# A change to a kernel

A Trainium2 kernel in Tile. Each change is traced through the code before it is run; then its result is given, and at the end why.

## The inputs

From the reference program:

~~~python
D_MODEL = 1024
BATCH = 1
SEQ = 1024
DEPTH = 1
CHUNK = 64
PLE_DIM = 256
ROPE_THETA = 10000.0
NORM_EPS = 1e-6
GLA_HEADS = 4
GLA_WIDTH = D_MODEL // 2
GLA_DK = GLA_WIDTH // 2 // GLA_HEADS
GLA_DV = GLA_WIDTH // GLA_HEADS
GLA_GATE_RANK = 16
GLA_GATE_NORM = 16.0
DIFF_HEADS = 4
DIFF_WIDTH = D_MODEL - GLA_WIDTH
DIFF_DV = DIFF_WIDTH // DIFF_HEADS
DIFF_DQK = DIFF_DV // 2
Q_BLOCK = 128
D_FF = 256 * ((8 * D_MODEL // 3 + 255) // 256)
CONV_W = 3
IN_SIZES = (GLA_HEADS * GLA_DK, GLA_HEADS * GLA_DK, GLA_WIDTH, GLA_WIDTH, GLA_GATE_RANK,
            DIFF_WIDTH, DIFF_WIDTH, DIFF_WIDTH)
IN_COLS = sum(IN_SIZES)
kernel_name = "hymba_gla_diffattn_convffn_ple"
_first_inputs = setup_inputs
_narrow_inputs = setup_inputs
~~~

The reference program's inputs, by name, type and shape:

~~~text
x: float32 [1, 1024, 1024]
p: float32 [1, 1, 1024, 256]
positions: int32 [1, 1024]
norm_mix: float32 [1, 1024]
w_in: float32 [1, 1024, 3088]
w_a_up: float32 [1, 16, 256]
b_a: float32 [1, 256]
gla_norm: float32 [1, 512]
lam_q1: float32 [1, 64]
lam_k1: float32 [1, 64]
lam_q2: float32 [1, 64]
lam_k2: float32 [1, 64]
diff_norm: float32 [1, 512]
w_out: float32 [1, 1024, 1024]
norm_ffn: float32 [1, 1024]
w_up: float32 [1, 1024, 5632]
conv_w: float32 [1, 3, 5632]
conv_b: float32 [1, 5632]
w_down: float32 [1, 2816, 1024]
norm_ple: float32 [1, 1024]
w_ple_gate: float32 [1, 1024, 1024]
w_ple_proj: float32 [1, 256, 1024]
norm_final: float32 [1024]
~~~

## The kernel

This version passes the check below. Parts that the changes do not touch are left out, as marked.

~~~python
import heapq
from contextlib import ExitStack
import concourse.bass as bass
import concourse.tile as tile
from concourse import mybir
from concourse.masks import make_identity
from concourse._compat import with_exitstack
F32 = mybir.dt.float32
F32R = mybir.dt.float32r
I32 = mybir.dt.int32
BF16 = mybir.dt.bfloat16
AF = mybir.ActivationFunctionType
ALU = mybir.AluOpType
AX = mybir.AxisListType
PSUM = bass.MemoryType.PSUM
P = 128
# ... lines 17 to 23 stand in the diff
GLO = (0, 1)
M03 = 2
LATE = 1
EARLY = 5
PSC = 4
LASTQ = 6
WOD = 16.0
WOS = 2
SQA = 0
FILL_END = 4
ROWS = 6
PRI = [1, 2, 1, 4, 3, 2, 1, 1]
DEL = [1.5, 5.0, 4.0, 2.6]
LOW = ['wo2', 'pp', 'wpp']
T = 1024
D = 1024
KB = D // P
HALF = 512
# ... lines 42 to 44 left out
DFF = 2816
NJ = DFF // P
# ... lines 47 to 60 left out
class Line:
    def __init__(self):
        self.now, self.n = 0.0, 0
        self.free = {"A": 0.0, "V": 0.0, "G": 0.0}
        self.todo = {"A": [], "V": [], "G": []}
        self.done, self.held, self.alias = {}, {}, {}
    def op(self, eng, cols, fn, prio=2, after=(), delay=0.0, key=None):
        self.n += 1
        key = key or self.n
        o = [eng, 0.07 + cols * {"A": 0.00087, "V": 0.00104, "G": 0.0023}[eng], fn, prio, list(after), self.now + delay, key]
        self.place(o)
        return key
# ... lines 73 to 96 left out
    def mark(self, key, t):
        self.done[key] = t
        for o in self.held.pop(key, []):
            self.place(o)
    def step(self, cost):
        self.now += cost
        while self.next(self.now):
            pass
    def need(self, *keys):
        for key in keys:
            while key not in self.done:
                if not self.next(1e9):
                    raise ValueError(key)
            self.now = max(self.now, self.done[key] + 0.1)
@with_exitstack
def kernel_body(ctx: ExitStack, tc: tile.TileContext, a, out, dbg=None):
    nc = tc.nc
    act, dve, pool, pe, sp = nc.scalar, nc.vector, nc.gpsimd, nc.tensor, nc.sync
    def mm(o, l, r, start, stop):
        return pe.matmul(o, l, r, start=start, stop=stop)
    def mm3(o, lh, ll, rh, rl, start, stop):
        mm(o, lh, rh, start, False)
        mm(o, lh, rl, False, False)
        mm(o, ll, rh, False, stop)
    def split(raw, hi, lo, lo_eng=None):
        act.copy(hi, raw)
        (lo_eng or dve).tensor_sub(lo, raw, hi.bitcast(F32))
    cst = ctx.enter_context(tc.tile_pool(name="cst", bufs=1))
    dram = ctx.enter_context(tc.tile_pool(name="dram", bufs=1, space=bass.MemoryType.DRAM))
    wp = ctx.enter_context(tc.tile_pool(name="wp", bufs=2))
    xu = ctx.enter_context(tc.tile_pool(name="xu", bufs=16))
    sm = ctx.enter_context(tc.tile_pool(name="sm", bufs=3))
    def ctile(shape, dt=F32, name="c"):
        wcnt[0] += 1
        return wp.tile(shape, dt, name=f"{name}{wcnt[0]}", tag="c", bufs=2)
# ... lines 132 to 134 left out
    ones_d = ones_r.bitcast(F32)
# ... lines 136 to 151 left out
    def after(ins):
# ... lines 153 to 157 left out
    wcnt = [0]
    def xt(shape, dt=F32R):
        wcnt[0] += 1
        return xu.tile(shape, dt, name=f"xt{wcnt[0]}", tag="xu")
    def raw_tile(src, shape):
        t = wp.tile(shape, F32, name=f"raw{wcnt[0]}", tag="raw")
# ... lines 164 to 166 left out
    def load_w(src, shape, lo_eng=None, new=None):
        raw = raw_tile(src, shape)
        n = wcnt[0]
        if new is None:
            hi = wp.tile(shape, F32R, name=f"wh{n}", tag="w", bufs=8)
            lo = wp.tile(shape, F32R, name=f"wl{n}", tag="w", bufs=8)
        else:
            hi, lo = new(0), new(1)
# ... lines 175 to 180 left out
    pp_d = dram.tile([2, 4, P, 2, HALF], F32, name="pp_d")
# ... lines 182 to 184 left out
    with ExitStack() as ph:
        r1 = ph.enter_context(tc.tile_pool(name="r1", bufs=1, side="right"))
        pd = ph.enter_context(tc.tile_pool(name="pd", bufs=2, space=PSUM))
        pm = ph.enter_context(tc.tile_pool(name="pm", bufs=1, space=PSUM))
        pn = ph.enter_context(tc.tile_pool(name="pn", bufs=1, space=PSUM))
        rstd = cst.tile([P, T], F32, name="rstd")
# ... lines 191 to 213 left out
        with tc.tile_pool(name="st", bufs=1, side="right") as st:
# ... lines 215 to 228 left out
            for h in range(2):
                acc = st.tile([P, HALF], F32, name="acc", bufs=2)
                g_ps = [pb.tile([P, HALF], F32, name=f"gps{i}", tag="gv") for i in range(4)]
                for kp in range(4):
                    raw = st.tile([P, 2, HALF], F32, name="xraw", bufs=4)
                    if h == 0 and kp < FIRST:
                        wraw = wp.tile([P, 2, HALF], F32, name=f"wraw{kp}", tag="raw")
                        wcnt[0] += 1
                        hi, lo = (wp.tile([P, 2, HALF], F32R, name=f"{n}{wcnt[0]}", tag="w", bufs=8) for n in ("wh", "wl"))
# ... lines 238 to 261 left out
                    sq = st.tile([P, 2, HALF], F32, name="sq", bufs=2)
# ... lines 263 to 268 left out
                    if kp == 3:
                        ms = pm.tile([P, HALF], F32, name=f"ms{h}", tag="m")
# ... lines 271 to 327 left out
        with ExitStack() as gs:
# ... lines 329 to 365 left out
            S = [None, None]
# ... lines 367 to 409 left out
            def mix(h, hp, qf, qb, kf, kbt, kdT, dec):
# ... lines 411 to 415 left out
                    at = g.tile([P, 2, P], F32, name="at", bufs=2)
# ... lines 417 to 450 left out
                for e in range(2):
                    hd = 2 * hp + e
                    last = e == 1
                    sq = g.tile([P, HALF], F32, name="sb" if last else "gsq")
# ... lines 455 to 458 left out
                    ms = pm.tile([P, HALF], F32, name="gms", tag="m")
# ... lines 460 to 504 left out
        def yt(shape, dt=F32R):
            wcnt[0] += 1
            return yu.tile(shape, dt, name=f"yt{wcnt[0]}", tag="yu")
# ... lines 508 to 532 left out
        for hd in range(4):
            wg = load_fm(4 + hd)
            z = yt([P, T], F32)
            for h in range(2):
                cs = slice(h * HALF, (h + 1) * HALF)
                ps = fm(*wg, h)
                dve.tensor_mul(z[:, cs], ps, rstd[:, cs])
            with after(last_exp):
                last_silu = act.activation(z, z, AF.Silu)
            on = yt([P, T], F32)
            sp.dma_start(on, on_d[hd])
            dve.tensor_mul(on, on, z)
            if hd % 2 == 0:
                ogp = [[yt([P, 2, HALF]) for i in range(2)] for h in range(2)]
            for h in range(2):
                split(on[:, h * HALF:(h + 1) * HALF], ogp[h][0][:, hd % 2], ogp[h][1][:, hd % 2])
            og.append([[ogp[h][i][:, hd % 2] for i in range(2)] for h in range(2)])
        load_v(0)
        with after(last_silu):
            tab2 = act.preload_act_table_set(LN_EXP)
    pd = ctx.enter_context(tc.tile_pool(name="pd2", bufs=2, space=PSUM, reuse_waits="tile"))
    pt = ctx.enter_context(tc.tile_pool(name="pt", bufs=1, space=PSUM, reuse_waits="tile"))
    hs, U = [[], []], {}
    def hblk(h, fb):
        return hs[h][fb // 2][:, fb % 2]
    sqs = {}
    def proj2(h, sq_tile):
        hs_ = slice(h * HALF, (h + 1) * HALF)
        for q in range(4):
            hs[h].append((xt if h else yt)([P, 2, HALF], F32))
            sp.dma_start(hs[h][q], h1_d[h, q])
        for fb in range(KB):
            q, b = divmod(fb, 2)
            fs = slice(fb * P, (fb + 1) * P)
            if fb > 1:
                line.need(("h", h, fb - 2))
            ps = pd.tile([P, HALF], F32, name="psw2", tag="d")
            for k in range(4):
                mm3(ps, wo2[k][0][:, fs], wo2[k][1][:, fs], od[k][0][:, hs_], od[k][1][:, hs_], k == 0, k == 3)
                line.step(0.68)
                if k < 3:
                    yield
            def add(fb=fb, q=q, b=b, ps=ps):
                dve.tensor_add(hblk(h, fb), hblk(h, fb), ps)
                if b:
                    sp.dma_start(h2_d[h, q], hs[h][q])
# ... lines 579 to 585 stand in the diff
                if not (h and q == 3):
                    k_ = line.op("G", HALF, lambda q=q: pool.tensor_add(sqs[h, q][:, 0], sqs[h, q][:, 0], sqs[h, q][:, 1]),
                                 1, (k_,), key=("sq", h, 0) if q == 0 else None)
                    if q:
                        line.op("G", HALF, lambda q=q: pool.tensor_add(sqs[h, q][:, 0], sqs[h, q][:, 0], sqs[h, q - 1][:, 0]),
                                1, (k_, ("sq", h, q - 1)), key=("sq", h, q))
            yield
    def rooted(key, ms, rs, new):
        tmp = []
        def sqr():
            tmp.append(new())
            act.activation(tmp[0], rs, AF.Square)
        k_ = None
        for e, fn in (
                ("A", lambda: act.activation(rs, ms, AF.Ln, bias=epsc)),
                ("A", lambda: act.activation(rs, rs, AF.Exp, scale=-0.5)),
                ("A", sqr),
                ("V", lambda: dve.scalar_tensor_tensor(out=tmp[0], in0=ms, scalar=EPS, in1=tmp[0],
                                                       op0=ALU.add, op1=ALU.mult)),
                ("V", lambda: dve.scalar_tensor_tensor(out=rs, in0=tmp[0], scalar=3.0, in1=rs,
# ... lines 606 to 611 stand in the diff
    sched.enter_context(tc.manual_schedule(engines={pe.engine, act.engine, dve.engine}))
    with ExitStack() as ph:
        ap_ = ph.enter_context(tc.tile_pool(name="at1", bufs=1, side="right", reuse_waits="tile"))
        aq = ph.enter_context(tc.tile_pool(name="at2", bufs=1, side="right", reuse_waits="tile"))
        pS = ph.enter_context(tc.tile_pool(name="pS", bufs=2, space=PSUM, reuse_waits="tile"))
        po = ph.enter_context(tc.tile_pool(name="po2", bufs=1, space=PSUM, reuse_waits="tile"))
        nrow = ap_.tile([1, 2, 64], BF16, name="nrow")
# ... lines 619 to 628 stand in the diff
                sp.dma_start(raw, src)
            else:
                raw = raw_tile(src, shape)
            two = [lambda t: t[:, 0:HALF], lambda t: t[:, HALF:T]] if len(shape) == 2 else [lambda t: t[:, 0], lambda t: t[:, 1]]
            hl = []
            def do(f):
                if not hl:
                    hl.extend((new(shape), new(shape)))
                    store(*hl)
                act.copy(f(hl[0]), f(raw))
            for i, f in enumerate(two):
                mid = line.op("A", HALF, lambda f=f: do(f), prio, (wait,) if wait else (), delay + 0.5 * i)
                le, lo_ = ("G", pool) if key[0] in LOW else ("V", dve)
                line.op(le, HALF, lambda f=f: lo_.tensor_sub(f(hl[1]), f(raw), f(hl[0]).bitcast(F32)), prio, (mid,),
                        key=key if i else None)
        def diff_v_end(tb, ps):
# ... lines 645 to 652 left out
            def rest(i):
                nonlocal t
                if i == 0:
                    t = wp.tile([P, 2, HALF], F32R, name="dvt", tag="raw")
# ... lines 657 to 660 left out
                sp.dma_start(dv_d[i, tb, :, P:], t.bitcast(F32)[:, i, P:])
            a_ = line.op("A", P, lambda: first(0), 1)
            line.op("V", P, lambda: first(1), 1, (a_,), key=("v", tb))
            a_ = line.op("A", 384, lambda: rest(0), PRI[7] if tb > 5 else 1, delay=0.0 if tb < 6 else DEL[2])
            line.op("V", 384, lambda: rest(1), PRI[7] if tb > 5 else 1, (a_,), key=("e", tb))
        def score(w, hd, j, i, mp):
            qb = 2 * j + i
            W = (qb + 1) * P
            if mp == 0:
                w.append([sm.tile([P, 2], F32, name="ssum"), None])
# ... lines 671 to 695 left out
            k_ = line.op("V", W, lambda: dve.tensor_reduce(out=nb, in_=s[:, 0:W], op=ALU.max, axis=AX.X, negate=True), 2)
# ... lines 697 to 721 left out
            line.op("V", wid, lambda: dve.tensor_sub(tl[:, 0:wid], tp[:, 0:wid], th[:, 0:wid].bitcast(F32)), 0, (k_,),
                    key=("t", hd, j, kp))
# ... lines 724 to 740 left out
        def squares(hd, j, o):
            sq = ap_.tile([P, 256], F32, name="asq", tag="aon", bufs=4)
            osb = ap_.tile([P, 256], F32, name="osb", tag="aon", bufs=4)
            k_ = line.op("V", 256, lambda: dve.tensor_copy(osb, o), PRI[0], key=("o", hd, j))
# ... lines 745 to 763 left out
                    ("V", lambda: dve.scalar_tensor_tensor(out=sq, in0=ms, scalar=mlim, in1=sq,
                                                           op0=ALU.is_lt, op1=ALU.mult)),
                    ("A", lambda: act.activation(on, sq, AF.Square)),
                    ("V", lambda: dve.scalar_tensor_tensor(out=on, in0=ms, scalar=leps, in1=on,
                                                           op0=ALU.add, op1=ALU.mult)),
                    ("V", lambda: dve.scalar_tensor_tensor(out=sq, in0=on, scalar=3.0, in1=sq,
                                                           op0=ALU.subtract, op1=ALU.mult)),
# ... lines 771 to 773 left out
            line.op("V", 256, lambda: dve.tensor_sub(ol[:, oc], osb, oh[:, oc].bitcast(F32)), 3, (k_,), key=("n", hd, j))
            issued.add((hd, j))
        def load_part(h):
            load_split(a["w_ple_proj"][h], [P, 2, HALF], yt, DEL[0], lambda hi, lo: wpp.update({h: (hi, lo)}),
                       ("wpp", h), PRI[2], yt)
            load_split(a["pT"][h], [P, 2, HALF], yt, DEL[1], lambda hi, lo: pp.update({h: (hi, lo)}), ("pp", h), PRI[2],
                       wait=("wpp", h))
        def beside():
            wo = {}
            for tbs in ((0,), (1,), (2,), (3,), (4,), (5,), (6, 7)):
                line.need(*[("e", tb - 2) for tb in tbs if tb > 1])
                ps = [pd.tile([P, HALF], F32, name="pst", tag="d") for tb in tbs]
                for kb in range(KB):
                    for t_, tb in zip(ps, tbs):
                        tm(t_, dvw, tb, (kb,))
                        line.step(0.64)
                        if (tb, kb % 2) == (7, 1):
                            line.mark(("dvw", kb // 2), line.now)
# ... lines 792 to 794 left out
                        if tbs[0] == 6 and tb == 6 and kb % 2 == 0:
                            k = kb // 2
                            load_split(a["w_out"][k * P:(k + 1) * P, :], [P, D], wt, DEL[3],
                                       lambda hi, lo, k=k: wo.update({k: (hi, lo)}), ("wo", k), PRI[3], wait=("dvw", k))
                        if (kb, tb) != (KB - 1, tbs[-1]):
                            yield
                for t_, tb in zip(ps, tbs):
                    diff_v_end(tb, t_)
                yield
            line.need(*[("wo", k) for k in range(4)])
            for h in range(2):
                r = raw_tile(a["xT"][h, 0], [P, 2, HALF])
                for q in range(4):
                    for b in range(2):
                        fs = slice((2 * q + b) * P, (2 * q + b + 1) * P)
                        ps = pd.tile([P, HALF], F32, name="psw", tag="d")
                        for k in range(4):
                            mm3(ps, wo[k][0][:, fs], wo[k][1][:, fs], og[k][h][0], og[k][h][1], k == 0, k == 3)
                            line.step(0.64)
                            if k < 3:
                                yield
                        def add(h=h, q=q, b=b, ps=ps, r=r):
                            dve.tensor_add(r[:, b], r[:, b], ps)
                            if b:
                                sp.dma_start(h1_d[h, q], r)
                        line.op("V", 512, add, PRI[5], key=("w", h, q, b))
                        if b == 0 and q < 3:
                            if h and q == 0:
                                line.need(("pp", 0))
                            rn = raw_tile(a["xT"][h, q + 1], [P, 2, HALF])
                        yield
# ... lines 826 to 850 stand in the diff
            for _ in proj2(0, lambda q: aq.tile([P, 2, HALF], F32, name="sq3", tag=("p1024", "p1")[q % 2])):
                yield
        issued = set()
        more = beside()
        steps = [(hd, j) for hd in range(4) for j in range(4)]
        ws = [[] for _ in steps]
        def work(n, ahead):
            items = []
            if ahead < len(steps):
                hd, j = steps[ahead]
                for i in range(2):
                    for mp in range(2):
                        items.append(((2 * j + i + 1) * 0.107, lambda i=i, mp=mp: score(ws[ahead], hd, j, i, mp)))
# ... lines 864 to 870 left out
        def run(items):
            for _, f in items:
                f()
        def shares(items, weights):
            tot, acc, c, k = sum(x[0] for x in items), 0.0, 0.0, 0
            for wt in weights:
                acc += wt
                out_ = []
                while k < len(items) and (c + 0.5 * items[k][0] <= tot * acc / sum(weights) or acc >= sum(weights) - 1e-6):
                    c += items[k][0]
                    out_.append(items[k])
                    k += 1
                yield out_
# ... lines 884 to 888 left out
        run(work(FILL[0], 0))
        run(work(FILL[1], 1))
        last = None
        for n, (hd, j) in enumerate(steps):
# ... lines 893 to 901 left out
            if n == 12:
                for k in range(4):
                    load_split(a["w_out"][(4 + k) * P:(5 + k) * P, :], [P, D], wt, WOD + WOS * k,
                               lambda hi, lo, k=k: wo2.update({k: (hi, lo)}), ("wo2", k), 5, yt)
            parts = shares(work(FILL[n + 2], n + 2), SHARE + [1.5] * j)
# ... lines 907 to 925 left out
        for _ in more:
            pass
        line.need(("sq", 0, 3))
    ph = ctx.enter_context(ExitStack())
    fp = ph.enter_context(tc.tile_pool(name="fp", bufs=1, side="right", reuse_waits="tile"))
    cwt = fp.tile([P, 2 * NJ, 4], F32, name="cwt")
    sp.dma_start(cwt, a["conv"])
    dve.tensor_scalar(out=gfin, in0=gfin, scalar1=-0.5, scalar2=None, op0=ALU.mult)
    pu = tc.alloc_tile_pool(name="pu", bufs=5, space=PSUM, reuse_waits="tile")
    NP = 2
    def stile(shape=(P, T), dt=F32):
        wcnt[0] += 1
        return fp.tile(list(shape), dt, name=f"s{wcnt[0]}", tag="s", bufs=4)
# ... lines 939 to 947 stand in the diff
        def hi():
            hl.extend((new([P, 2, HALF]), new([P, 2, HALF])))
            act.copy(hl[0], src())
        k_ = line.op("A", T, hi, prio, after)
        line.op("V", T, lambda: dve.tensor_sub(hl[1], src(), hl[0].bitcast(F32)), prio, (k_,), key=(name, q))
    def scaled(h, q):
        k_ = None
        for b in range(2):
            fb = 2 * q + b
            k_ = line.op("V", HALF, lambda fb=fb: dve.scalar_tensor_tensor(
                out=hblk(h, fb), in0=hblk(h, fb), scalar=gffn[:, fb:fb + 1], in1=rstd[:, h * HALF:(h + 1) * HALF],
                op0=ALU.mult, op1=ALU.mult), 1, (("r", h),) + ((k_,) if k_ else ()), key=("x", h, q) if b else None)
    def sums():
        b11, b21, b12, b22 = hs[0][0:2], hs[0][2:4], hs[1][0:2], hs[1][2:4]
        t1 = {}
        for q in range(2):
            scaled(1, q)
            def sub(q=q):
                t1[q] = xt([P, 2, HALF], F32)
                dve.tensor_sub(t1[q], b12[q], b11[q])
            line.op("V", T, sub, 1, (("x", 1, q),), key=("t1", q))
            operand("T1", q, lambda q=q: t1[q], xt, (("t1", q),))
        for q in range(2):
            scaled(1, 2 + q)
            operand("B22", q, lambda q=q: b22[q], xt, (("x", 1, 2 + q),), 2)
        for q in range(2):
            line.op("V", T, lambda q=q: dve.tensor_sub(b12[q], b22[q], b12[q]), 3, (("t1", q), ("x", 1, 2 + q)), key=("t3", q))
            operand("T3", q, lambda q=q: b12[q], xt, (("t3", q), ("T1", 0), ("T1", 1)), 3)
        for q in range(2):
            line.op("V", T, lambda q=q: dve.tensor_add(b11[q], b12[q], b11[q]), 4, (("t3", q), ("B11", q)), key=("t2", q))
            operand("T2", q, lambda q=q: b11[q], xt, (("t2", q), *[(n, i) for n in ("B22", "T3") for i in range(2)]), 4)
        for q in range(2):
            line.op("V", T, lambda q=q: dve.tensor_sub(b21[q], b21[q], b11[q]), 5, (("t2", q), ("B21", q)), key=("t4", q))
# ... lines 981 to 1026 stand in the diff
    def bank(key):
        if len(last_read) >= 5:
            line.need(last_read[-5])
        last_read.append(key)
        return pu.tile([P, HALF], F32, name="psu", tag="u")
    def product(n, name, ps, more=False):
        w, c, u = PRODUCTS[name]
        line.need(("w", w, n))
        wh, wl = W[n][w]
        for kb in range(4):
            line.need((u, kb // 2))
            uh, ul = U[u][kb // 2]
            for l, r, i in ((wh, uh, 0), (wh, ul, 1), (wl, uh, 2)):
                pe.matmul(ps, l[:, c + kb], r[:, kb % 2], start=(kb, i) == (0, 0) and not more, stop=(kb, i) == (3, 2),
                          skip_group_check=more)
            line.step(0.68)
        line.mark((name, n), line.now)
    S = {}
    def first_tile(n):
        S[n, 0] = stile()
    def evict1(n, x):
        def copy():
            first_tile(n)
            act.copy(S[n, 0][:, HALF:T], x)
        line.op("A", HALF, copy, 0, ((("cv", n - 2),) if n > 1 else ()) + ((("cg", n - 2),) if n > 1 else ()), key=("s1", n))
    def evict_c11(n, x):
        line.op("A", HALF, lambda: act.copy(S[n, 0][:, 0:HALF], x), 0, (("s1", n),), key=("C11", n))
    def add_to(n, i, lo, ps, key, after, src=None):
        def fn():
            if (n, i) not in S:
                S[n, i] = stile()
            o = S[n, i][:, lo:lo + HALF]
            j, l = src or (i, lo)
            dve.tensor_add(o, S[n, j][:, l:l + HALF], ps)
        line.op("V", HALF, fn, 0, after, key=key)
    def conv(n):
        c_ = {}
        def taps(i, name, after):
            blk = n + i * NJ
            def first():
                c_[i] = ctile([P, T])
                act.activation(c_[i], S[n, i], AF.Identity, scale=cwt[:, blk, 2:3], bias=cwt[:, blk, 3:4])
            k_ = line.op("A", T, first, 1, after + ((("mul", n - 1),) if n else ()))
            for d in (1, 2):
                k_ = line.op("V", T * 1.05, lambda d=d: dve.scalar_tensor_tensor(
                    out=c_[i][:, d:T], in0=S[n, i][:, 0:T - d], scalar=cwt[:, blk, 2 - d:3 - d], in1=c_[i][:, d:T],
                    op0=ALU.mult, op1=ALU.add), 2, (k_,), key=(name, n) if d == 2 else None)
        taps(1, "cv", (("C21", n), ("C22", n)))
        taps(0, "cg", (("C11", n), ("C12", n)))
        k_ = line.op("A", T, lambda: act.activation(c_[0], c_[0], AF.Gelu_apprx_tanh), 1, (("cg", n),))
        def mul():
# ... lines 1078 to 1094 stand in the diff
        def c22():
            o = S[n, 1][:, HALF:T]
# ... lines 1097 to 1102 stand in the diff
        add_to(n, 0, HALF, z, ("C12", n), (("C21", n),))
        conv(n)
    def pair(n, then=None):
        y = bank(("U2", n))
        product(n, "P6", y)
        if then:
            then(0)
        x = bank(("C11", n))
        product(n, "P1", x)
        evict1(n, x)
        add_to(n, 0, HALF, y, ("U2", n), (("s1", n),))
        w = bank(("C21", n))
        product(n, "P7", w)
        add_to(n, 1, HALF, w, ("U3", n), (("U2", n),), (0, HALF))
        z = bank(("C12", n))
        product(n, "P5", z)
        add_to(n, 1, HALF, z, ("C22", n), (("U3", n),))
        line.need(("s1", n))
        product(n, "P2", x, True)
        evict_c11(n, x)
        line.need(("U3", n))
        if then:
            then(1)
        product(n, "P4", w, True)
        add_to(n, 1, 0, w, ("C21", n), (("U2", n),), (0, HALF))
        line.need(("C22", n))
        product(n, "P3", z, True)
        add_to(n, 0, HALF, z, ("C12", n), (("C21", n),))
        conv(n)
    G = {}
    def load_j(j, new_g, new_w, raw_g, delay):
        rg = raw_g()
        sp.dma_start(rg, g_d[j])
        rw = raw_like((P, D))
        sp.dma_start(rw, a["w_down"][j * P:(j + 1) * P, :])
        for key, raw, new in (("dw", rw, new_w), ("dg", rg, new_g)):
            hl = []
            G[key, j] = hl
            def hi(hl=hl, raw=raw, new=new):
                hl.extend((new([P, T], F32R), new([P, T], F32R)))
                act.copy(hl[0], raw)
            k_ = line.op("A", T, hi, 3, delay=delay)
            line.op("V", T, lambda hl=hl, raw=raw: dve.tensor_sub(hl[1], raw, hl[0].bitcast(F32)), 3, (k_,), key=(key, j))
    def down_mm(ps, j, h, fb, start, stop):
        line.need(("dg", j), ("dw", j))
        (gh, gl), (dh, dl) = G["dg", j], G["dw", j]
        hs_, fs = slice(h * HALF, (h + 1) * HALF), slice(fb * P, (fb + 1) * P)
        mm3(ps, dh[:, fs], dl[:, fs], gh[:, hs_], gl[:, hs_], start, stop)
        line.step(0.68)
    nb = [0]
    def down_add(h, fb, ps, key):
        line.op("V", HALF, lambda: dve.tensor_add(hblk(h, fb), hblk(h, fb), ps), 0, key=key)
    def down_group(js, first=False, then=None):
        jobs = [(h, fb) for h in range(2) for fb in range(KB)]
        if first:
            group, jobs = jobs[:5], jobs[5:]
            ps = {}
            for x in group:
                nb[0] += 1
                ps[x] = bank(("down", nb[0]))
            for j in js:
                for x in group:
                    down_mm(ps[x], j, *x, j == js[0], j == js[-1])
            for i, x in enumerate(group):
                down_add(*x, ps[x], ("down", nb[0] - 4 + i))
        for i, (h, fb) in enumerate(jobs):
            nb[0] += 1
            ps = bank(("down", nb[0]))
            for j in js:
                down_mm(ps, j, h, fb, j == js[0], j == js[-1])
# ... lines 1173 to 1183 stand in the diff
            line.step(0.86)
# ... lines 1185 to 1227 stand in the diff
            if i == 0 and n + 1 < NJ:
                raws_up(n + 1)
                prep_cd(n + 1, 3, delay=4.0)
                prep_a(n + 1, 3, delay=8.0)
# ... lines 1232 to 1241 stand in the diff
        js.append(list(range(j0, j0 + c)))
        j0 += c
# ... lines 1244 to 1259 stand in the diff
            sp.dma_start(hs[h][q], h2_d[h, q])
    sgen = lambda: stile()
    down_group(js[0], True, lambda: load_group(1, sgen, 8.0))
    down_group(js[1], then=lambda: load_group(2, sgen, 6.0))
    down_group(js[2], then=lambda: load_group(3, sgen, 8.0))
    down_group(js[3], then=lambda: (load_group(4, sgen, 6.0), load_group(5, sgen, 6.0)))
    line.step(1000)
    prev, gts = ([(*G["dg", j], *G["dw", j]) for j in js[i]] for i in (4, 5))
    pu.release()
    pg = ph.enter_context(tc.tile_pool(name="pg", bufs=5, space=PSUM, reuse_waits="tile"))
    tab3 = act.preload_act_table_set(LN_EXP)
    line = Line()
    raws = {}
    def fetch(fb):
        raws[fb] = raw_tile(a["w_gate"][fb], [P, KB, P])
    def gate_split(fb, delay=0.0):
        lo_eng = "G" if fb in GLO else "V"
        def do():
            if fb in (2, 3):
                hl = [dtile((P, KB, P), F32R) for _ in range(2)]
            elif fb in (4, 5):
                hl = [xt([P, KB, P]) for i in range(2)]
            else:
                wcnt[0] += 1
                hl = [wp.tile([P, KB, P], F32R, name=f"wg{wcnt[0]}_{i}", tag="w", bufs=8) for i in range(2)]
            wg[fb] = hl
            act.copy(hl[0], raws[fb])
        k_ = line.op("A", T, do, 3, delay=delay)
# ... lines 1288 to 1290 left out
    def down_block(h, fb, gs, then=None):
        hs_ = slice(h * HALF, (h + 1) * HALF)
        fs = slice(fb * P, (fb + 1) * P)
# ... lines 1294 to 1297 left out
        ps = pg.tile([P, HALF], F32, name="psg", tag="g") if early else pd.tile([P, HALF], F32, name="psf", tag="d")
        for i, (gh, gl, dh, dl) in enumerate(gs):
            mm3(ps, dh[:, fs], dl[:, fs], gh[:, hs_], gl[:, hs_], i == 0, i == NP - 1)
        line.step(1.293)
        k_ = line.op("V", HALF, lambda: dve.tensor_add(hblk(h, fb), hblk(h, fb), ps), 0, key=("d", nd[0]))
# ... lines 1303 to 1305 left out
    def last_down(h, fb):
        def then(k_):
            if fb % 2 == 0:
                vv[h].append(tuple((xt if h else yt)([P, 2, HALF]) for _ in range(2)))
            hi, lo = (x[:, fb % 2] for x in vv[h][-1])
            k1 = line.op("A", HALF, lambda: act.activation(hi, hblk(h, fb), AF.Copy, scale=gple[:, fb:fb + 1]), 1, (k_,))
            line.op("V", HALF, lambda: dve.scalar_tensor_tensor(
                out=lo, in0=hblk(h, fb), scalar=gple[:, fb:fb + 1], in1=hi.bitcast(F32), op0=ALU.mult,
                op1=ALU.subtract), 1, (k1,), key=("v", h, fb))
            if fb % 2:
                q = fb // 2
                st = norm.setdefault(h, {})
                def square():
                    st[q] = stile((P, 2, HALF))
                    act.activation(st[q], hs[h][q], AF.Square)
                k1 = line.op("A", T, square, 2, (k_,) + ((("sq", h, q - 1),) if q > 1 else ()))
                k1 = line.op("G", HALF, lambda: pool.tensor_add(st[q][:, 0], st[q][:, 0], st[q][:, 1]), 1, (k1,),
                             key=("sq", h, q) if q == 0 else None)
                if q:
                    line.op("G", HALF, lambda: pool.tensor_add(st[q][:, 0], st[q][:, 0], st[q - 1][:, 0]), 1,
                            (k1, ("sq", h, q - 1)), key=("sq", h, q))
        down_block(h, fb, gts, then)
    def mean(h):
        line.need(("sq", h, 3))
        st = norm[h]
        st["ms"] = pt.tile([P, HALF], F32, name="ms3", tag="t")
# ... lines 1332 to 1344 left out
        k_ = line.op("A", W, ln, 0)
        k_ = line.op("A", W, ex, 0, (k_,))
        k_ = line.op("A", W, sqr, 0, (k_,))
        k_ = line.op("V", W, lambda: dve.scalar_tensor_tensor(out=tmp[0], in0=ms, scalar=EPS, in1=tmp[0],
                                                              op0=ALU.add, op1=ALU.mult), 0, (k_,))
        line.op("V", W, lambda: dve.scalar_tensor_tensor(out=rs, in0=tmp[0], scalar=3.0, in1=rs,
                                                         op0=ALU.subtract, op1=ALU.mult), 0, (k_,), key=key)
    ng, free = [0], []
    def gate(h, c0, c1, fb, st):
        W = c1 - c0
# ... lines 1355 to 1370 left out
        W = c1 - c0
# ... lines 1372 to 1390 left out
        k_ = line.op("V", W, scale, 1, [("r", h, 0)] + free[-2:-1], key=gkey)
        k_ = line.op("A", W, tanh, 1, (k_, st["root"]))
        k_ = line.op("V", W, lambda: dve.scalar_tensor_tensor(out=sg[0], in0=sg[0], scalar=1.0, in1=pr,
                                                              op0=ALU.add, op1=ALU.mult), 1, (k_,))
        k_ = line.op("V", W, lambda: dve.scalar_tensor_tensor(out=o, in0=sg[0], scalar=0.5, in1=o,
                                                              op0=ALU.mult, op1=ALU.add), 1, (k_,))
        free.append(k_ if fb == 0 else ("a", h, c0, fb))
        k_ = line.op("V" if fb == KB - 1 else "A", W, square, 1, (k_,), key=("q", h, c0, fb))
        if fb and not (end and fb >= LASTQ):
            e = "V" if end or fb > 5 else "G"
            line.op(e, W, lambda: (dve if e == "V" else pool).tensor_add(st["acc"], st["acc"], sg[0]),
                    2, (k_, ("q", h, c0, fb - 1) if fb == 1 else ("a", h, c0, fb - 1)), key=("a", h, c0, fb))
        if end and fb >= LASTQ:
            st["last", fb] = sg
    def mean2(h, c0, c1, st):
        st["ms"] = pt.tile([P, HALF], F32, name="ms4", tag="t")[:, 0:c1 - c0]
# ... lines 1407 to 1417 left out
        W = c1 - c0
# ... lines 1419 to 1425 left out
        for fb in range(KB):
# ... lines 1427 to 1443 left out
    with tc.manual_schedule(engines={pool.engine}):
# ... lines 1445 to 1448 left out
        for fb in range(KB):
# ... lines 1450 to 1452 left out
        for fb in range(KB):
# ... lines 1454 to 1459 left out
        part = PARTS[0]
        st = {}
        ready = []
        for fb in range(KB):
# ... lines 1464 to 1482 left out
        for fb in range(4, KB):
            x = gate(*part, fb, st)
            added(*part, fb, st, *x)
        for part_n in PARTS[1:]:
# ... lines 1487 to 1494 left out
            part, st = part_n, sn
# ... lines 1496 to 1506 left out
def layout(i):
# ... lines 1508 to 1519 left out
    for pr in range(2):
        for base in (1552, 2064):
            for xx in range(2):
                cols = np.concatenate([base + 64 * (4 * pr + j) + 32 * xx + ar(32) for j in range(4)])
# ... lines 1524 to 1526 left out
    conv = np.concatenate([np.asarray(i["conv_w"])[0], np.asarray(i["conv_b"])], axis=0)
# ... lines 1528 to 1561 left out
~~~

## The check

Each version is built for the chip and then run in the instruction-level simulator with its race detector on. The run must end, and the outputs must be finite and agree with the reference within bounds. A version can fail by a data race, a semaphore race, a deadlock, NaN or inf, wrong values, a read of memory that it has not written, or a refusal by the build. The simulator fills memory that was never written with NaN and refuses most reads of bytes that still belong to an earlier tile. Tile gives a tile its slot at its first write; tiles of one tag take their slots in the order in which the code first writes them, while other ready work may be reordered; a deadlock over slots is found when the kernel is built.

## Change 1, to the kernel above

~~~diff
--- before.py
+++ after.py
@@ -17,7 +17,7 @@
 WARM = 9
 FIRST = 1
 GAK = 0
-FILL = [10, 8, 6, 15, 12, 13, 6, 10, 12, 9, 7, 10, 10, 6, 7, 9, 11, 8]
+FILL = [10, 8, 6, 15, 12, 13, 6, 9, 10, 8, 6, 9, 9, 7, 5, 6, 5, 8]
 SHARE = [1.19, 3.5999999999999996]
 CV = 4
 PARTS = ((0, 0, 512), (1, 0, 256), (1, 256, 512))
@@ -579,7 +579,7 @@
             def square(q=q):
                 sqs[h, q] = sq_tile(q)
                 act.activation(sqs[h, q], hs[h][q], AF.Square)
-            k_ = line.op("V", HALF, add, 1, key=("h", h, fb))
+            k_ = line.op("V", HALF, add, 0, key=("h", h, fb))
             if b:
                 k_ = line.op("A", T, square, 1, (k_,) + ((("sq", h, q - 1),) if q > 1 else ()),
                              key=("sq", h, 3) if h and q == 3 else None)
@@ -606,6 +606,72 @@
                                                        op0=ALU.subtract, op1=ALU.mult))):
             k_ = line.op(e, HALF, fn, 0, (k_,) if k_ else ())
         line.op("V", 0, lambda: None, 0, (k_,), key=key)
+    pp, wpp = {}, {}
+    def embedding(c, new, cost):
+        for h in range(2):
+            line.need(("pp", h), ("wpp", c))
+            for q in (2 * c, 2 * c + 1):
+                r = new([P, 2, HALF])
+                for b in range(2):
+                    fs = slice((2 * (q % 2) + b) * P, (2 * (q % 2) + b + 1) * P)
+                    ps = pd.tile([P, HALF], F32, name="psp", tag="d")
+                    for k in range(2):
+                        mm3(ps, wpp[c][0][:, k, fs], wpp[c][1][:, k, fs], pp[h][0][:, k], pp[h][1][:, k],
+                            k == 0, k == 1)
+                        line.step(cost)
+                        if k < 1:
+                            yield
+                    def copy(h=h, q=q, b=b, ps=ps, r=r):
+                        act.copy(r[:, b], ps)
+                        if b:
+                            sp.dma_start(pp_d[h, q], r)
+                    line.op("A", HALF, copy, PRI[6], key=("y", h, q, b))
+                    yield
+        line.mark(("emb", c), line.now)
+    def wt(shape, dt=F32R):
+        wcnt[0] += 1
+        return wp.tile(shape, dt, name=f"wt{wcnt[0]}", tag="w", bufs=8)
+    W = {}
+    def raws_up(n, new=None, which=(0, 1)):
+        for i in which:
+            t = (new or dtile)((P, KB, P))
+            sp.dma_start(t, a["w_up"][n + i * NJ])
+            W.setdefault(n, {})["raw", i] = t
+    def parted(n, name, src, shape, new, prio, after, delay):
+        cols = shape[1] * shape[2]
+        hl = []
+        W[n][name] = hl
+        def hi():
+            hl.extend(new())
+            act.copy(hl[0], src())
+        k_ = line.op("A", cols, hi, prio, after, delay)
+        line.op("V", cols, lambda: dve.tensor_sub(hl[1], src(), hl[0].bitcast(F32)), prio, (k_,), key=("w", name, n))
+    def prep_a(n, prio=3, delay=0.0, new=None, after=()):
+        parted(n, "a", lambda: W[n]["raw", 0], (P, KB, P), new or (lambda: (yt([P, KB, P]), yt([P, KB, P]))), prio, after, delay)
+    def prep_b(n, prio=3, after=(), delay=0.0):
+        def new():
+            t = dtile((P, 2, 4, P), F32R)
+            return t[:, 0], t[:, 1]
+        parted(n, "b", lambda: W[n]["raw", 1][:, 4:8], (P, 4, P), new, prio, after, delay)
+    def prep_cd(n, prio=3, after=(), delay=0.0, new=None, late=()):
+        new = new or raw_like
+        rg, rv = W[n]["raw", 0], W[n]["raw", 1]
+        s_ = {}
+        def s1():
+            s_["c"] = new((P, KB, P))
+            dve.tensor_add(s_["c"][:, 0:4], rv[:, 0:4], rv[:, 4:8])
+        k_ = line.op("V", HALF, s1, prio, after, delay)
+        k_ = k2 = line.op("V", HALF, lambda: dve.tensor_sub(s_["c"][:, 4:8], s_["c"][:, 0:4], rg[:, 0:4]), prio, (k_,), delay)
+        parted(n, "c", lambda: s_["c"], (P, KB, P), lambda: (wt([P, KB, P]), wt([P, KB, P])), prio, (k_, *late), delay)
+        def s3():
+            s_["d"] = new((P, KB, P))
+            dve.tensor_sub(s_["d"][:, 0:4], rg[:, 0:4], rv[:, 0:4])
+        k_ = line.op("V", HALF, s3, prio, (k2,), delay)
+        k_ = line.op("V", HALF, lambda: dve.tensor_sub(s_["d"][:, 4:8], rg[:, 4:8], s_["c"][:, 4:8]), prio, (k_,), delay)
+        parted(n, "d", lambda: s_["d"], (P, KB, P), lambda: (wt([P, KB, P]), wt([P, KB, P])), prio, (k_, *late), delay)
+    def raw_like(shape):
+        wcnt[0] += 1
+        return wp.tile(list(shape), F32, name=f"raw{wcnt[0]}", tag="raw")
     wo2 = {}
     dvw = [load_w(a["wtm"][1, i], [P, 2, HALF]) for i in range(4)]
     sched = ctx.enter_context(ExitStack())
@@ -619,10 +685,6 @@
         pool.memset(nrow[:, 0], 1.0)
         pool.memset(nrow[:, 1], NEG)
         line = Line()
-        pp, wpp = {}, {}
-        def wt(shape):
-            wcnt[0] += 1
-            return wp.tile(shape, F32R, name=f"wt{wcnt[0]}", tag="w", bufs=8)
         def load_split(src, shape, new, delay, store, key, prio=4, via=None, wait=None):
             if via:
                 raw = via(shape, F32)
@@ -826,25 +888,10 @@
                     r = rn
                 line.need(("w", h, 3, 1))
                 load_part(h)
-            for h, c in ((0, 0), (1, 0), (0, 1), (1, 1)):
-                line.need(("pp", h), ("wpp", c))
-                for q in (2 * c, 2 * c + 1):
-                    r = wp.tile([P, 2, HALF], F32, name="ppo", tag="raw")
-                    for b in range(2):
-                        fs = slice((2 * (q % 2) + b) * P, (2 * (q % 2) + b + 1) * P)
-                        ps = pd.tile([P, HALF], F32, name="psp", tag="d")
-                        for k in range(2):
-                            mm3(ps, wpp[c][0][:, k, fs], wpp[c][1][:, k, fs], pp[h][0][:, k], pp[h][1][:, k],
-                                k == 0, k == 1)
-                            line.step(0.64)
-                            if k < 1:
-                                yield
-                        def copy(h=h, q=q, b=b, ps=ps, r=r):
-                            act.copy(r[:, b], ps)
-                            if b:
-                                sp.dma_start(pp_d[h, q], r)
-                        line.op("A", 512, copy, PRI[6], key=("y", h, q, b))
-                        yield
+            for _ in embedding(0, raw_like, 0.64):
+                yield
+            raws_up(0, raw_like)
+            prep_a(0, 4, 6.0)
             while (3, 1) not in issued:
                 yield
             line.need(*[("n", k, i) for i in range(2) for k in range(4)], *[("wo2", k) for k in range(4)])
@@ -939,9 +986,6 @@
     def dtile(shape=(P, T), dt=F32):
         wcnt[0] += 1
         return fp.tile(list(shape), dt, name=f"d{wcnt[0]}", tag="d", bufs=4)
-    def wt(shape, dt=F32R):
-        wcnt[0] += 1
-        return wp.tile(shape, dt, name=f"wt{wcnt[0]}", tag="w", bufs=8)
     def operand(name, q, src, new, after, prio=1):
         hl = []
         U.setdefault(name, {})[q] = hl
@@ -981,46 +1025,6 @@
         done4 = [(n, i) for n in ("t4", "T2") for i in range(2)]
         for q in range(2):
             operand("T4", q, lambda q=q: b21[q], yt, (*done4, *((("T4", 0), ("P2", 0)) if q else ())), 5)
-    W = {}
-    def raws_up(n, which=(0, 1)):
-        for i in which:
-            t = dtile((P, KB, P))
-            sp.dma_start(t, a["w_up"][n + i * NJ])
-            W.setdefault(n, {})["raw", i] = t
-    def parted(n, name, src, shape, new, prio, after, delay):
-        cols = shape[1] * shape[2]
-        hl = []
-        W[n][name] = hl
-        def hi():
-            hl.extend(new())
-            act.copy(hl[0], src())
-        k_ = line.op("A", cols, hi, prio, after, delay)
-        line.op("V", cols, lambda: dve.tensor_sub(hl[1], src(), hl[0].bitcast(F32)), prio, (k_,), key=("w", name, n))
-    def prep_a(n, prio=3, delay=0.0):
-        parted(n, "a", lambda: W[n]["raw", 0], (P, KB, P), lambda: (yt([P, KB, P]), yt([P, KB, P])), prio, (), delay)
-    def prep_b(n, prio=3, after=(), delay=0.0):
-        def new():
-            t = dtile((P, 2, 4, P), F32R)
-            return t[:, 0], t[:, 1]
-        parted(n, "b", lambda: W[n]["raw", 1][:, 4:8], (P, 4, P), new, prio, after, delay)
-    def prep_cd(n, prio=3, after=(), delay=0.0):
-        rg, rv = W[n]["raw", 0], W[n]["raw", 1]
-        s_ = {}
-        def s1():
-            s_["c"] = raw_like((P, KB, P))
-            dve.tensor_add(s_["c"][:, 0:4], rv[:, 0:4], rv[:, 4:8])
-        k_ = line.op("V", HALF, s1, prio, after, delay)
-        k_ = k2 = line.op("V", HALF, lambda: dve.tensor_sub(s_["c"][:, 4:8], s_["c"][:, 0:4], rg[:, 0:4]), prio, (k_,), delay)
-        parted(n, "c", lambda: s_["c"], (P, KB, P), lambda: (wt([P, KB, P]), wt([P, KB, P])), prio, (k_,), delay)
-        def s3():
-            s_["d"] = raw_like((P, KB, P))
-            dve.tensor_sub(s_["d"][:, 0:4], rg[:, 0:4], rv[:, 0:4])
-        k_ = line.op("V", HALF, s3, prio, (k2,), delay)
-        k_ = line.op("V", HALF, lambda: dve.tensor_sub(s_["d"][:, 4:8], rg[:, 4:8], s_["c"][:, 4:8]), prio, (k_,), delay)
-        parted(n, "d", lambda: s_["d"], (P, KB, P), lambda: (wt([P, KB, P]), wt([P, KB, P])), prio, (k_,), delay)
-    def raw_like(shape):
-        wcnt[0] += 1
-        return wp.tile(list(shape), F32, name=f"raw{wcnt[0]}", tag="raw")
     PRODUCTS = {"P1": ("a", 0, "B11"), "P2": ("a", 4, "B21"), "P3": ("d", 4, "B22"), "P4": ("b", 0, "T4"),
                 "P5": ("c", 0, "T1"), "P6": ("c", 4, "T2"), "P7": ("d", 0, "T3")}
     last_read = []
@@ -1078,17 +1082,53 @@
             dve.tensor_mul(c_[0], c_[0], c_[1])
             sp.dma_start(g_d[n], c_[0])
         line.op("V", T, mul, 2, (k_, ("cv", n)), key=("mul", n))
-    def pair_first(n):
+    def first_pairs(then):
+        ns, z, w, y = (0, 1), {}, {}, {}
+        for n in ns:
+            z[n] = bank(("C12", n))
+            product(n, "P5", z[n])
+            def keep(n=n):
+                S[n, 1] = stile()
+                act.copy(S[n, 1][:, HALF:T], z[n])
+            line.op("A", HALF, keep, 0, key=("s5", n))
+        for n in ns:
+            line.need(("s5", n))
+            product(n, "P3", z[n], True)
+        then()
+        for n in ns:
+            w[n] = bank(("C21", n))
+            product(n, "P7", w[n])
+        for n in ns:
+            y[n] = pd.tile([P, HALF], F32, name="psu", tag="d")
+            product(n, "P6", y[n])
+            add_to(n, 0, HALF, y[n], ("U2", n), (("s1", n),))
+            def c22(n=n):
+                o = S[n, 1][:, HALF:T]
+                dve.tensor_add(o, o, S[n, 0][:, HALF:T])
+            line.op("V", HALF, c22, 0, (("U2", n), ("s5", n)), key=("c22", n))
+            add_to(n, 1, HALF, w[n], ("C22", n), (("c22", n),))
+        for n in ns:
+            line.need(("C22", n))
+            product(n, "P4", w[n], True)
+            add_to(n, 1, 0, w[n], ("C21", n), (("U2", n),), (0, HALF))
+            add_to(n, 0, HALF, z[n], ("C12", n), (("C21", n),))
+            conv(n)
+    def last_pair(n, then):
         z = bank(("C12", n))
         product(n, "P5", z)
         def keep():
             S[n, 1] = stile()
             act.copy(S[n, 1][:, HALF:T], z)
-        line.op("A", HALF, keep, 0, key=("s5", n))
+        line.op("A", HALF, keep, 0, (("cv", n - 2), ("cg", n - 2)), key=("s5", n))
+        then(0)
         w = bank(("C21", n))
         product(n, "P7", w)
         line.need(("s5", n))
         product(n, "P3", z, True)
+        then(1)
+        x = bank(("C11", n))
+        product(n, "P1", x)
+        evict1(n, x)
         y = bank(("U2", n))
         product(n, "P6", y)
         add_to(n, 0, HALF, y, ("U2", n), (("s1", n),))
@@ -1097,6 +1137,9 @@
             dve.tensor_add(o, o, S[n, 0][:, HALF:T])
         line.op("V", HALF, c22, 0, (("U2", n), ("s5", n)), key=("c22", n))
         add_to(n, 1, HALF, w, ("C22", n), (("c22", n),))
+        then(2)
+        product(n, "P2", x, True)
+        evict_c11(n, x)
         line.need(("C22", n))
         product(n, "P4", w, True)
         add_to(n, 1, 0, w, ("C21", n), (("U2", n),), (0, HALF))
@@ -1173,11 +1216,10 @@
             down_add(h, fb, ps, ("down", nb[0]))
             if then and i == 0:
                 then()
-    raws_up(0)
-    prep_a(0, 3, 4.0)
-    prep_b(0, 3, (), 5.0)
+    prep_cd(0, 5, new=dtile, late=(("wo2",),))
+    raws_up(1, which=(0,))
     for n, _ in enumerate(proj2(1, lambda q: stile((P, 2, HALF)))):
-        if n == 8:
+        if n == 3:
             line.need(("sq", 0, 3))
             ms = pt.tile([P, HALF], F32, name="ms3", tag="t")
             mm(ms, ones_d, sqs[0, 3][:, 0], True, True)
@@ -1185,43 +1227,42 @@
             rooted(("r", 0), ms, rstd[:, 0:HALF], lambda: stile()[:, 0:HALF])
             for q in range(4):
                 scaled(0, q)
-                operand(("B11", "B21")[q // 2], q % 2, lambda q=q: hs[0][q], yt, (("x", 0, q),), 2)
-        if n == 12:
-            raws_up(1, (0,))
-            prep_a(1, 3, 4.0)
-    x = [None, None]
-    x[0] = bank(("C11", 0))
-    product(0, "P1", x[0])
-    evict1(0, x[0])
-    line.need(("sq", 1, 2))
-    ms = pt.tile([P, HALF], F32, name="ms3", tag="t")
-    mm(ms, ones_d, sqs[1, 2][:, 0], True, False)
-    line.need(("sq", 1, 3))
-    for b in range(2):
-        mm(ms, ones_d, sqs[1, 3][:, b], False, b == 1)
-    line.step(2.6)
-    rooted(("r", 1), ms, rstd[:, HALF:T], lambda: stile()[:, 0:HALF])
-    sums()
-    prep_cd(0, 2)
-    line.need(("s1", 0))
-    product(0, "P2", x[0], True)
-    evict_c11(0, x[0])
-    x[1] = bank(("C11", 1))
-    product(1, "P1", x[1])
-    evict1(1, x[1])
-    line.need(("s1", 1))
-    product(1, "P2", x[1], True)
-    evict_c11(1, x[1])
+                operand(("B11", "B21")[q // 2], q % 2, lambda q=q: hs[0][q], yt,
+                        (("x", 0, q), *((("emb", 1),) if q > 1 else ())), 2)
+    line.mark(("wo2",), line.now)
+    prep_a(1, 3, 0.0, lambda: (dtile((P, KB, P), F32R), dtile((P, KB, P), F32R)), (("w", "d", 0),))
+    x = []
+    for n in range(2):
+        x.append(bank(("C11", n)))
+        product(n, "P1", x[n])
+        evict1(n, x[n])
+        if n == 0:
+            line.need(("sq", 1, 2))
+            ms = pt.tile([P, HALF], F32, name="ms3", tag="t")
+            mm(ms, ones_d, sqs[1, 2][:, 0], True, False)
+            line.need(("sq", 1, 3))
+            for b in range(2):
+                mm(ms, ones_d, sqs[1, 3][:, b], False, b == 1)
+            line.step(2.6)
+            rooted(("r", 1), ms, rstd[:, HALF:T], lambda: stile()[:, 0:HALF])
+            sums()
     line.need(("w", "d", 0))
-    raws_up(1, (1,))
+    raws_up(1, which=(1,))
     prep_cd(1, 6, (), 4.0)
-    pair_first(0)
-    prep_b(1, 4)
-    line.need(("w", "d", 1))
-    raws_up(2)
-    for f in (prep_cd, prep_a):
-        f(2, 3, delay=6.0)
-    pair_first(1)
+    for _ in embedding(1, ctile, 0.68):
+        pass
+    for n in range(2):
+        line.need(("s1", n))
+        product(n, "P2", x[n], True)
+        evict_c11(n, x[n])
+    prep_b(0, 2)
+    def ahead2():
+        line.need(("w", "b", 0), ("w", "d", 1))
+        prep_b(1, 6)
+        raws_up(2)
+        for f in (prep_cd, prep_a):
+            f(2, 7, delay=6.0)
+    first_pairs(ahead2)
     prep_b(2, 3)
     def ahead(n):
         def then(i):
@@ -1232,10 +1273,9 @@
             elif i == 1:
                 pass
         return then
-    for n in range(2, NJ):
+    for n in range(2, NJ - 1):
         pair(n, ahead(n))
-        if n + 1 < NJ:
-            prep_b(n + 1, 1)
+        prep_b(n + 1, 1)
     groups = [(6, 0), (3, 1), (6, 0), (3, 1), (2, 2), (2, 3)]
     js, j0 = [], 0
     for c, _ in groups:
@@ -1244,16 +1284,17 @@
     low = lambda shape: xt(shape)
     def low_w(k):
         return wt if k < 4 else xt
-    def load_group(i, raw_g, gap):
+    def load_group(i, raw_g, gap, part=slice(None)):
         kind = groups[i][1]
-        for k, j in enumerate(js[i]):
+        for k, j in list(enumerate(js[i]))[part]:
             if kind == 0:
                 load_j(j, xt, low_w(k), raw_g, gap * k)
             elif kind == 1:
                 load_j(j, yt, yt if k == 0 else dtile, raw_g, gap * k)
             else:
                 load_j(j, xt, xt if kind == 2 else wt, raw_g, gap * k)
-    load_group(0, dtile, 5.0)
+    last_pair(NJ - 1, lambda i: load_group(0, dtile, 0.0, slice(i - 1, i)) if i else None)
+    load_group(0, dtile, 3.0, slice(2, None))
     for h in range(2):
         hs[h] = [yt([P, 2, HALF], F32) for _ in range(4)]
         for q in range(4):
~~~

### Trace

1. Hunks in order.
- `FILL` gets new numbers. In `proj2`, `add` goes to priority 0.
- `pp, wpp`, `wt`, `W`, `raws_up`, `parted`, the `prep_*` functions and `raw_like` move up. `embedding` is new (PSUM tag "d" of `pd`, DRAM `pp_d`).
- `beside` runs `embedding(0, raw_like, 0.64)`, then `raws_up(0, raw_like)` (tag "raw") and `prep_a(0, 4, 6.0)` (`yt`).
- `first_pairs` replaces `pair_first`, and `last_pair` is new.
- The feed-forward prologue is reordered: `prep_cd(0, 5, new=dtile, ...)`, `prep_a(1, ...)` into `dtile`, `embedding(1, ctile, 0.68)`, `prep_b(0, 2)`, `ahead2`. It touches tags "d" (bufs=4), "raw" (default 2), "w" (8), "c" (2).
- The loop stops at `NJ - 1`, and `load_group` takes a `part`.

2. Names. `embedding` and the preparations use `line`, `pd`, `yt` and, as a default, `dtile`. `line` and `dtile` are set later in the same function but before the calls: `raws_up(0, raw_like)` passes its own allocator, and `prep_a(0, ...)` uses `yt`. `W[0]["raw", i]` is written by the DMA in `raws_up(0, raw_like)`, ahead of `prep_a(0)`. The lookups close.

3. `embedding` coverage. For c=0, q is 0 and 1; for c=1, q is 2 and 3; h is 0 and 1 in both. All eight `pp_d[h, q]` are still written. Columns are `2 * (q % 2) + b`, so 0..3, as before. `ctile([P, 2, HALF])` has 4096 bytes per partition, the same as `[P, T]`. This closes.

4. Do the new gates get released? `("wo2",)` is marked after the `proj2(1)` loop, and `("emb", 1)` at the end of `embedding(1, ...)`. B21 waits for `("emb", 1)`, and its first consumer is P2, issued after that embedding. T4 chunk 1 waits for `("P2", 0)`, which is marked before `first_pairs`. No key is awaited ahead of its mark.

5. Slots of `yt`: its `bufs` line is left out, so no total is formed. The wait on `("emb", 1)` keeps B21 from asking for slots while `pp` and `wpp[1]` live.

6. "raw", two slots. `raws_up(0, raw_like)` fills both. `raw(0,1)` is read last by `prep_b(0)`. `prep_cd(1, 6, (), 4.0)` takes two more: its "c" can use the slot of `raw(0,0)`, but its "d" needs that of `raw(0,1)`, so `s3` must stand behind b(0)'s subtraction on VectorE. Only priority orders this: 6 against 2. Between them stand `sums()`, roughly 20 us of VectorE work at priorities 1 to 5, while `embedding(1)` (16 × 0.68 = 10.9) and two P2 (2 × 2.72) run. It probably holds, but no key closes it; it stays open as a possible cycle.

7. "d", four slots, by first write. `raws_up(1, which=(0,))` takes one at once by DMA. `s_["c"]` and `s_["d"]` of `prep_cd(0)` make three. `prep_a(1, ...)` waits for `("w", "d", 0)`, after which those two are released; with the earlier one live it takes two, a1hi and a1lo. `raws_up(1, which=(1,))` makes raw(1,0), a1hi, a1lo, raw(1,1): exactly four. `prep_b(0, 2)` comes after P2 of n=1, the last reader of "a" for n=1, so b(0) gets a slot. The count holds up to here.

8. Next, `ahead2`, called in `first_pairs` after P3 of both n and before P7:
`line.need(("w", "b", 0), ("w", "d", 1))`, `prep_b(1, 6)`, `raws_up(2)`.
`prep_b` only queues operations through `line.op`, and its tile is made inside `hl.extend(new())` when the operation is emitted. `raws_up(2)` calls `sp.dma_start` directly. So the first writes come as raw(2,0), raw(2,1), then b(1).
Live when b(1) is first written:
- b(0): read by P4 of n=0, which lies later in `first_pairs`;
- raw(1,1): `prep_b(1)` itself reads `W[1]["raw", 1][:, 4:8]`;
- raw(2,0) and raw(2,1): read by `prep_cd(2)` and `prep_a(2)`, priority 7 with delay 6.0, and raw(2,1) also by b(2).
raw(1,0), a1hi and a1lo are free by then; b(0) and the two new raws use those three. Four slots are held, and b(1) is the fifth tile.

9. Which release can come first? raw(1,1) cannot: b(1) is its reader. raw(2,0) needs `prep_cd(2)` and `prep_a(2)`, queued behind at lower priority and later time on the same engines. That leaves b(0), released by `product(n, "P4", w[n], True)` for n=0.

10. Can P4(0) run while b(1) waits? `sched` puts PE, ACT and DVE under `manual_schedule`, and a page of the Trainium skill has ScalarE and VectorE as strict FIFO. b(1)'s `act.copy` has no predecessor and no delay, so it is emitted during P7(0) and P7(1), about 5.4 us of steps, and ScalarE then has little else. Its `dve.tensor_sub` follows about a microsecond later in the modelled time, which knows nothing of slots. Only then does P6(0) step for 2.72 us, and only then are `add_to(... ("U2", n) ...)`, `c22` and `("C22", n)` of n=0 queued. So on VectorE the b(1) subtraction stands ahead of the C22 addition.
P4(0) accumulates into `w[0]`, which C22 reads first: `line.need(("C22", n))` and the write-after-read on that bank put P4(0) after C22.
The cycle: b(1) copy waits for b(0)'s slot; the slot waits for P4(0); P4(0) waits for C22(0) on VectorE; C22(0) is behind b(1)'s subtraction; that waits for b(1)'s copy.

11. Could VectorE be busy enough to push the subtraction behind C22(0)? Before `ahead2` goes on, `("w", "d", 1)` at priority 6 is already done, so priority 1 to 5 work is mostly drained. The remainder cannot fill more than 8 us: `prep_cd(2)` is delayed 6.0 at priority 7. The body of `next` is left out, but a ready operation on an idle engine is evidently emitted in `step`. The old order avoided this: `prep_b(1, 4)` came after `pair_first(0)`, so P4(0) was already issued. The steady loop likewise calls `prep_b(n + 1, 1)` after `pair(n, ...)`.

12. Remaining places. `first_pairs` takes `y[n]` from `pd`, two slots, and uses five `pu` banks or fewer at a time through `bank`. In `last_pair`, `part` slices 0, 1 and 2 onward cover group 0 once each. `S[n, 1] = stile()` in `keep` waits for `cv` and `cg` of n - 2. Nothing here comes before step 10.

13. Weighing. The certain-looking fault is the fifth "d" tile: b(1) needs the slot of b(0), whose last reader is ordered behind b(1) itself. The "raw" slot hazard of step 6 would end the same way. Wrong values or stale reads would need a run that gets past the build. The forecast is a slot deadlock found when the kernel is built.

Verdict before the run: it deadlocks (chance of passing: 10 in 100).

### Result

The version deadlocked.

~~~text
DeadlockException: Deadlock detected!
Tile d220_5505 (needed by I-5506, InstTensorCopy from kernel.py::646) is waiting for a slot of tag 'd' of pool 'fp' (bufs=4); all of that tag's slots are held by d177_5259, d203_5416, d218_5497, d219_5499.
If the tiles on a line above must be live at the same time, raise bufs= for their tag or give some of them another tag.
  line 1599, in kernel: with tile.TileContext(nc) as tc:
~~~

## Trying a fix

Steps 8 to 10 found it. In the message `d220_5505` is likely b(1), wanted by the copy I-5506; of the holders, `d218_5497` and `d219_5499` are likely the raws of n=2, `d177_5259` raw(1,1), `d203_5416` b(0). b(1) has to queue behind P4 of n=0.

~~~diff
--- before.py
+++ after.py
@@ -1259,5 +1259,5 @@
     def ahead2():
         line.need(("w", "b", 0), ("w", "d", 1))
-        prep_b(1, 6)
+        prep_b(1, 1, (("P4", 0),))
         raws_up(2)
         for f in (prep_cd, prep_a):
~~~

`product` marks `("P4", 0)` once those matmuls are issued, so the copy into b(1) can no longer stand ahead of C22 of n=0, and b(0) frees its slot. P4 of n=1 asks for `("w", "b", 1)` only afterwards, so the key can be met. PE may wait there. The four-slot count of tag "d" now holds. Risks are a slot wait in the preparations of n=2, on the left-out `yt` total, or in `last_pair`, which the first fault could hide. Chance of passing: 75 in 100.

The patched version passed the check.

The patched version passed in the simulator's check; it was not run on a chip. It cures the fault. The priority change from 6 to 1 was not run without the new key. The patch gives up splitting b(1) during P7, P6 and P4 of n=0. "b(1) has to queue behind P4 of n=0" is too strict: starting `raws_up(2)` only after b(1) is written would also keep four tiles, by the count of first writes.

## Why change 1 failed

The deciding rule, stated with the check, is that Tile gives a slot at the first write, which `prep_b` defers to the emitted `hi` while `raws_up` starts its DMAs at once. The other half is the engine order that `manual_schedule` fixes. In the kernel before the change, `pair_first(0)` had issued P4 before `prep_b(1, 4)`.

On a chip. The build stops while the instructions are being ordered, so no program exists and nothing reaches a chip.

The trace in hindsight. Steps 8 to 10 decided it, and the run of the patched version bears them out.

Step 6, "roughly 20 us of VectorE work": by `op`'s cost, `sums()` queues 18 operations of 1.135 and 8 of 0.602, about 25.2. Its open doubt over tag "raw" is settled for the check: the patched version keeps `prep_cd(1, 6, (), 4.0)` and `prep_b(0, 2)` and builds.

Steps 10 and 11 rested on the left-out body of `next`, and "cannot fill more than 8 us" was an estimate. Step 5 left the `yt` slots open; the patched version builds with them unchanged.

To carry over. When tile creation is deferred inside a queued operation while a neighbouring call starts its DMA at once, count the tag's slots in order of first write. Where the count exceeds `bufs`, check that the readers of some held tile can all finish without waiting for the waiting tile's operations, whether through a key, through data or through the order of an engine's queue.
